# A change to a kernel

A Trainium2 kernel in raw Bass. Each change is traced through the code before it is run; then its result is given, and at the end why.

## The inputs

From the reference program:

~~~python
D_MODEL = 1024
BATCH = 1
SEQ = 512
DEPTH = 1
GRID_W = 64
CTX_LEN = 256
GLA_HEADS = 4
GLA_DK = 64
GLA_DV = 128
GLA_WIDTH = GLA_HEADS * GLA_DV
GATE_RANK = 16
GATE_NORMALIZER = 16.0
CHUNK = 64
POOL_WINDOWS = (2, 4, 8, 16)
POOL_GROUP = 128
POOL_WIDTH = POOL_GROUP * len(POOL_WINDOWS)
MIX_WIDTH = GLA_WIDTH + POOL_WIDTH
Q_COLS = GLA_HEADS * GLA_DK
K_COLS = GLA_HEADS * GLA_DK
V_COLS = GLA_WIDTH
G_COLS = GLA_WIDTH
A_COLS = 2 * GATE_RANK
P_COLS = POOL_WIDTH
OFF_K = Q_COLS
OFF_V = OFF_K + K_COLS
OFF_G = OFF_V + V_COLS
OFF_A = OFF_G + G_COLS
OFF_P = OFF_A + A_COLS
IN_COLS = OFF_P + P_COLS
N_GROUPS = 4
EXPERTS_PER_GROUP = 8
N_EXPERTS = N_GROUPS * EXPERTS_PER_GROUP
TOP_K_INNER = 2
D_EXPERT = 256
EPS = 1e-6
DEPTH_2 = 2
N_A_LAYERS = DEPTH_2 // 2
N_B_LAYERS = DEPTH_2 - N_A_LAYERS
GDN_HEADS = 8
GDN_DK = 128
GDN_DV = 128
GDN_KDIM = GDN_HEADS * GDN_DK
GDN_VDIM = GDN_HEADS * GDN_DV
QKV_DIM = 2 * GDN_KDIM + GDN_VDIM
CONV_WIDTH = 4
SB_HEADS = 8
def setup_inputs(seed=0):
    out = dict(first_inputs(seed))
    for name, value in second_inputs(seed + 1).items():
        if name != "x":
            out[name + "_2"] = value
    return out
def setup_inputs(seed=0):
    import zlib
    import numpy as np
    out = dict(_drawn_inputs(seed))
    spreads = {}
    factors = {'attn_norm_2': 5.377,
     'ffn_norm_2': 5.193,
     'gdn_o_gain_2': 8.0,
     'kv_norm_2': 23.134,
     'k_gain_2': 22.888,
     'sb_q_gain_2': 26.708}
    for name, (base, spread) in spreads.items():
        noise = np.random.default_rng([zlib.crc32(name.encode()), seed]).standard_normal(out[name].shape)
        drawn = base * np.exp(spread * noise) if base else spread * noise
        out[name] = __import__('jax').numpy.asarray(drawn.astype(out[name].dtype))
    for name, factor in factors.items():
        out[name] = (out[name] * factor).astype(out[name].dtype)
    return out
~~~

## The kernel

This version passes the check below. Parts that the changes do not touch are left out, as marked.

~~~python
from contextlib import ExitStack
import numpy as np
import concourse.bass as bass
from concourse import mybir
F32 = mybir.dt.float32
U8 = mybir.dt.uint8
F32R = mybir.dt.float32r
ALU = mybir.AluOpType
ACT = mybir.ActivationFunctionType
AX = mybir.AxisListType
P = 128
D = 1024
KT = D // P
T = 512
TT = T // P
CTX = 256
TA = T + CTX
EPS = 1e-6
SLOTS = 8
NEXP = 32
FF = 2816
FT = FF // P
HEADS = 8
GRID_W = 64
ROWS = T // GRID_W
WINDOWS = (2, 4, 8, 16)
LEVELS = 6
# ... lines 28 to 37 left out
        self.at, n = {}, 0
# ... lines 39 to 47 left out
TABLES = Cols([("ident", P), ("ones", P), ("fold", 2), ("hot", 15), ("incl", P), ("strict", P), ("after", P),
# ... lines 49 to 78 left out
        count = [np.clip(np.arange(n) + hi + 1, 0, n) - np.clip(np.arange(n) - lo, 0, n) for n in (ROWS, GRID_W)]
# ... lines 80 to 88 left out
    blocks, at = [], {}
# ... lines 90 to 101 left out
def flat(ap):
    return ap.rearrange("p a n -> p (a n)")
def program(nc, xT, ctxT, stream, experts, small, params, heads8, wdec, table, windows, outT):
    with ExitStack() as ctx:
        home = {}
# ... lines 107 to 110 left out
        def over(name, shape, dt, below, skip=0):
            return nc.alloc_sbuf_tensor_at(name, shape, dt, offset=home[below] + skip)
        live = []
        def sem(name):
            live.append(nc.alloc_semaphore(name))
            return live[-1]
# ... lines 117 to 122 left out
        ring = sb("ring", [P, SLOTS, 1024])
        ring_lo = over("ring_lo", [P, SLOTS, 1024], F32R, "ring")
        res = sb("res", [P, KT, T])
        hn = sb("hn", [P, KT, T])
        par = sb("par", [P, PARAMS.n])
        tab = sb("tab", [P, TABLES.n])
# ... lines 129 to 131 left out
        ps = ctx.enter_context(nc.psum_tensor("ps", [P, 8, 512], F32))
# ... lines 133 to 137 left out
        ones = tab[:, TABLES["ones"]]
        def col(name, i=0):
            a = PARAMS.at[name][0] + i
            return par[:, a:a + 1]
        block_in = [kept_sem(f"block_in{s}") for s in range(SLOTS)]
        blocks_done = kept_sem("blocks_done")
# ... lines 144 to 199 left out
        def norm(name, src, dst, gain, shift=None, n=T, also=None, loads=None):
# ... lines 201 to 237 left out
        def three(pe, out, w_hi, w_lo, a_hi, a_lo, start, stop):
            pe.matmul(out, w_hi, a_hi, start=start, stop=False)
            pe.matmul(out, w_lo, a_hi, start=False, stop=False)
            return pe.matmul(out, w_hi, a_lo, start=False, stop=stop)
# ... lines 242 to 249 left out
        mix = sb("mix", [P, KT, T], on=mixed)
# ... lines 251 to 258 left out
        SS = sb("SS", [P, 4, 12, P], on=gla)
# ... lines 260 to 266 left out
        h_hi, h_lo = over("h_hi", [P, KT, T], F32R, "SS"), over("h_lo", [P, KT, T], F32R, "hn")
# ... lines 268 to 270 left out
        w_hi, cum = over("in_whi", [P, 2, 1024], F32R, "kstT"), over("cum", [P, TA], F32, "kstT", 8192)
# ... lines 272 to 274 left out
        FIRST = TABLES["hot"].stop
# ... lines 276 to 281 left out
        cs_zero, cs_ready, squared, summed, root, row_kept, mod_turned, mod_ready, gready = (
            sem(n) for n in ("cs_zero", "cs_ready", "squared", "summed", "root", "row_kept", "mod_turned", "mod_ready",
                             "gready"))
        c_squared, c_summed, c_root = (sem(n) for n in ("c_squared", "c_summed", "c_root"))
        x2_in, folded = sem("x2_in"), sem("x_folded")
        h_scaled, h_rounded, h_split, c_scaled, c_rounded, c_split = (
            sem(n) for n in ("h_scaled", "h_rounded", "h_split", "c_scaled", "c_rounded", "c_split"))
        wd_zero, wd_in, wa_rounded, wa_split, w_rounded, w_split = (
            sem(n) for n in ("wd_zero", "wd_in", "wa_rounded", "wa_split", "in_w_rounded", "in_w_split"))
# ... lines 291 to 659 left out
        TILES, STEPS, AHEAD = (4, 5, 0, 3, 1, 2), 11, 3
# ... lines 661 to 664 left out
        sq = over("o_squares", [P, 4, T], F32, "kT")
# ... lines 666 to 675 left out
        OUT_BANK, WIN_BANK, MIX_BANK = (4, 4, 6, 6), (6, 6, 6, 4), (1, 4, 5, 1)
# ... lines 677 to 884 left out
                def gate(t):
                    ve.wait_ge(o_sq, t + 1)
                    ve.scalar_tensor_tensor(oT[:, :, tile_of(t)], oT[:, :, tile_of(t)], col("gla"), gs[:, :, tile_of(t)],
                                            ALU.mult, ALU.mult).then_inc(o_gated, 1)
# ... lines 889 to 923 left out
        def fast_project_out(name, act_in, first_block, gate, next_block, meanwhile=None, places=None):
# ... lines 925 to 931 left out
                    sem(f"{name}_{n}") for n in ("a_rounded", "a_split", "w_rounded", "used", "added"))
# ... lines 933 to 951 left out
                        def round_block(n):
                            b = first_block + n
                            act.wait_ge(block_in[b % SLOTS], 16 * (b // SLOTS + 1))
                            if n >= 2:
                                act.wait_ge(used, n - 1)
                            act.activation(w_hi[:, n % 2, :], ring[:, b % SLOTS, :], ACT.Copy).then_inc(w_rounded, 1)
# ... lines 958 to 964 left out
                        def rest_of_block(n):
                            ve.wait_ge(w_rounded, n + 1)
                            ve.tensor_tensor(w_lo[:, n % 2, :], ring[:, (first_block + n) % SLOTS, :],
                                             w_hi[:, n % 2, :].bitcast(F32), ALU.subtract).then_inc(blocks_done, 1)
# ... lines 969 to 1020 left out
        one = sb("one", [P, 8, TT, 1], on=moe)
# ... lines 1022 to 1048 left out
            sem(f"o_{n}") for n in ("a_rounded", "a_split", "w_rounded", "used", "added"))
# ... lines 1050 to 1064 left out
        sg = sb("sg", [P, 2, 256], on=moe)
# ... lines 1066 to 1315 left out
                def round_block(n):
                    b = BO + n
                    act.wait_ge(block_in[b % SLOTS], 16 * (b // SLOTS + 1))
                    if n >= 2:
                        act.wait_ge(o_used, n - 1)
                    act.activation(o_whi[:, n % 2, :], ring[:, b % SLOTS, :], ACT.Copy).then_inc(o_w_rounded, 1)
# ... lines 1322 to 1435 left out
                def rest_of_block(n):
                    ve.wait_ge(o_w_rounded, n + 1)
                    ve.tensor_tensor(o_wlo[:, n % 2, :], ring[:, (BO + n) % SLOTS, :],
                                     o_whi[:, n % 2, :].bitcast(F32), ALU.subtract).then_inc(blocks_done, 1)
# ... lines 1440 to 1626 left out
        Q = sb("Q", [P, HEADS, T], on=gdn)
        K = sb("K", [P, HEADS, T], on=gdn)
        Z = sb("Z", [P, HEADS, T], on=gdn)
# ... lines 1630 to 1639 left out
        sq = hctx[:, :, :].rearrange("p (u j b) t -> p u j (b t)", u=2, j=2)
        rs = sb("g_rs", [P, 2, 2, T], on=st)
# ... lines 1642 to 1644 left out
        relay, h_rounded, h_split, w_rounded, w_split = (
            sem(n) for n in ("g_relay", "g_h_rounded", "g_h_split", "g_w_rounded", "g_w_split"))
        merged, x_ready, squared_x, mean_sum, rooted_x, inverted_x, inv_out, fin_kept, scaled_x = (
            sem(f"j_{n}") for n in ("merged", "x_ready", "squared", "mean_sum", "rooted",
                                    "inverted", "inv_out", "fin_kept", "scaled"))
# ... lines 1650 to 1653 left out
        (gated_z, conv_step, conved, silued, squared, summed, mean_read, rooted, qk_step, qk_done) = (
            [sem(f"g_{n}{u}") for u in range(2)] for n in
            ("gated_z", "conv_step", "conved", "silued", "squared", "summed", "mean_read", "rooted",
             "qk_step", "qk_done"))
        with nc.Block() as block:
# ... lines 1659 to 1769 left out
                def rest_of_block(t, n):
                    pool.wait_ge(w_rounded, t * 8 + n + 1)
                    s = (BG + n) % SLOTS
                    pool.tensor_tensor(ring_lo[:, s, :], ring[:, s, :], g_w[:, n % 4, :].bitcast(F32), ALU.subtract
                                       ).then_inc(w_split, 1)
# ... lines 1775 to 1787 left out
            def _(act):
                def round_block(t, n):
                    s = (BG + n) % SLOTS
                    act.wait_ge(block_in[s], t * 16 + 16 * ((BG + n) // SLOTS + 1))
                    act.activation(g_w[:, n % 4, :], ring[:, s, :], ACT.Copy).then_inc(w_rounded, 1)
# ... lines 1793 to 1806 left out
                def round_x(t):
                    act.wait_ge(scaled_x, 8 * t + 8)
                    act.activation(inv_fin[:, t * P:(t + 1) * P], ps[:, 6 + t % 2, P:2 * P], ACT.Copy
                                   ).then_inc(fin_kept, 1)
                    for h in range(2):
                        act.activation(part(g_hi, t, h), part(hn, t, h), ACT.Copy).then_inc(h_rounded, 1)
# ... lines 1813 to 1973 left out
        KD = sb("KD", [P, HEADS, T], on=gdn)
# ... lines 1975 to 1985 left out
        S = {n: [sem(f"i_{n}{u}") for u in range(2)] for n in names}
# ... lines 1987 to 1996 left out
        with nc.Block() as block:
# ... lines 1998 to 2015 left out
            def _(pe):
# ... lines 2017 to 2054 left out
                def level(p, lv):
                    last = lv == LEVELS
# ... lines 2057 to 2187 left out
            def _(ve):
# ... lines 2189 to 2204 left out
                def read_products(p, u):
                    at = aT2[p % 2][:, u, :]
# ... lines 2207 to 2210 left out
                    ve.tensor_tensor(at, ps[:, 4 * u, :], at, ALU.mult).then_inc(S["dve"][u], 1)
# ... lines 2212 to 2247 left out
                for part in (difference, decays, read_products, first_level):
                    for u in range(2):
                        part(0, u)
# ... lines 2251 to 2278 left out
                            keep_kd(p + 1, 0)
                        if more and lv == 6:
                            keep_kd(p + 1, 1)
        st.close()
        retire()
        st = gdn.enter_context(ExitStack())
        St = sb("St", [P, HEADS, P], on=st)
        vn = sb("vn", [P, HEADS, P], on=st)
        nrm = sb("on_rows", [P, P], on=st)
        eps = sb("on_eps", [P, 1], on=st)
        sqb, tz = (hctx[:, :, :].rearrange("p a b -> p (a b)")[:, n * D:(n + 1) * D].rearrange("p (h t) -> p h t", t=P)
                   for n in range(2))
        w_hi, w_lo = over("t_whi", [P, 2, 1024], F32R, "KD"), over("t_wlo", [P, 2, 1024], F32R, "KD", 8192)
        a_hi, a_lo = over("gdnout_ahi", [P, KT, T], F32R, "K"), over("gdnout_alo", [P, KT, T], F32R, "Q")
        BGO = STREAM["gdnout"].start
        hot = TABLES["hot"].start + 7
        s_zero, ws_done, vn_done, so_done, sd_done, o_squared, o_kept2 = (
            [sem(f"{n}{g}") for g in range(2)]
            for n in ("s_zero", "ws_done", "vn_done", "so_done", "sd_done", "o_squared", "o_kept2"))
        s_next = [sem(f"s_next{g}") for g in range(2)]
        eps_set, n_sum, n_root, n_inv, a_done, w_rounded, used, added = (
            sem(f"on_{n}") for n in ("eps_set", "sum", "root", "inv", "a_done", "w_rounded", "used", "added"))
        n_back, z_scaled, x_ready, x_rounded, x_split = (
            [sem(f"on_{n}{g}") for g in range(2)] for n in ("back", "z_scaled", "x_ready", "x_rounded", "x_split"))
        def hs(g):
            return slice(4 * g, 4 * g + 4)
        def chunk(n):
            return slice(n * P, (n + 1) * P)
        def four_heads(x):
            return x.rearrange("p (h e) -> p h e", h=4)
        t_places = (over("t_hhi", [P, KT, T], F32R, "St"), over("t_hlo", [P, KT, T], F32R, "Z"),
                    over("t_act", [P, FT, T], F32, "mix"), over("t_sq", [P, KT, T], F32, "hn"),
                    over("t_rs", [P, T], F32, "St", 16384), over("t_ahi", [P, 2, T], F32R, "St", 18432),
                    over("t_alo", [P, 2, T], F32R, "St", 22528))
        PLACES = (4, 5, 6, 7, 0, 1, 2, 3)
        class Part:
            def __init__(self, **made):
                self.tensor, self.scalar, self.vector, self.gpsimd = (
# ... lines 2317 to 2359 stand in the diff
                    for n in PLACES:
# ... lines 2361 to 2497 stand in the diff
                                     ).then_inc(added, 1)
                    if beside is not None and n:
                        beside(ve, n - 1)
            return Part(tensor=tensor, scalar=scalar, vector=vector, gpsimd=gpsimd, scalar_beside=scalar_beside,
                        vector_beside=vector_beside, signals=(row_done, last_row, added))
        def last_heads(row_done, last_row, came):
            (copied, squared, summed, mean_read, rooted, inverted, normed, v_kept, h_rounded, h_split, w_rounded,
             used) = (sem(f"sb_{n}") for n in ("copied", "squared", "summed", "mean_read", "rooted", "inverted",
                                               "normed", "v_kept", "h_rounded", "h_split", "w_rounded", "used"))
            x_squared, x_added, x_summed, x_mean_read, x_eps_set, x_column, x_rooted = (
                sem(f"sb_x_{n}") for n in ("squared", "added", "summed", "mean_read", "eps_set", "column", "rooted"))
            h_hi, h_lo = t_places[0:2]
            kv_hi = over("t_kvhi", [P, KT, T], F32R, "mix")
            dead = home["tab"] + 4 * TABLES["level"].start
            kv_lo = over("t_kvlo", [P, KT, T], F32R, "tab", -(-(dead - 128) // 256) * 256 + 128 - home["tab"])
            sq_x = K
            x_mean = over("sb_mean", [P, T], F32, "St", 16384)
            x_eps = over("sb_eps", [P, 2, T], F32, "St", 18432)
            x_diag = over("sb_diag", [P, TT, P], F32, "St", 22528)
            x_inv = over("sb_inv", [P, TT, 1], F32, "St", 24576)
            sq = hctx[:, :, :].rearrange("p (j b) t -> p j (b t)", b=2)
            roots = [t_places[3][:, n, :] for n in range(8)]
            B2 = STREAM["sbq"].start
            TILES, BLOCKS = 2 * HEADS, 2 * HEADS + KT
            sums_after = {5: range(0, 4), 9: range(4, 8), 13: range(8, 12), 15: range(12, 16)}
            def bank(n):
                return ps[:, PLACES[n % 8], :]
            def tensor(pe):
                def sums(g):
                    for j in range(4):
                        pe.wait_ge(copied, 4 * g + j + 1)
                        pe.wait_ge(squared, 4 * g + j + 1)
                        pe.matmul(bank(4 * g + j), ones, sq[:, j, :], start=True, stop=True
                                  ).then_inc(summed, 1)
                for n in range(TILES):
                    g, j = n // 4, n % 4
                    if j == 2 and g:
# ... lines 2535 to 2540 left out
                    x_hi, x_lo = (h_hi, h_lo) if n < HEADS else (kv_hi, kv_lo)
                    for i, k in enumerate(PLACES if n == 0 else range(KT)):
                        c = slice(k * P, (k + 1) * P)
                        if n in (0, HEADS):
                            pe.wait_ge(h_split, n + i + 1)
                        m = three(pe, bank(n), w_hi[:, n % 2, c], w_lo[:, n % 2, c],
                                  x_hi[:, k, :], x_lo[:, k, :], i == 0, i == KT - 1)
                    m.then_inc(used, 1)
                    if n == 2:
                        pe.wait_ge(x_added, KT - 1)
                        pe.matmul(bank(7), ones, sq_x[:, 0, :], start=True, stop=True).then_inc(x_summed, 1)
                sums(TILES // 4 - 1)
                pe.wait_ge(mean_read, TILES)
                for k in range(KT):
                    pe.wait_ge(blocks_done, B2 + TILES + k + 1)
                    for n in range(8):
                        t, c = n // 2, slice((n % 2) * 512, (n % 2) * 512 + 512)
                        tokens = slice(t * P, (t + 1) * P)
                        m = three(pe, ps[:, n, :], kv_hi[:, k, tokens], kv_lo[:, k, tokens],
                                  w_hi[:, k % 2, c], w_lo[:, k % 2, c], k == 0, k == KT - 1)
                    m.then_inc(used, 1)
            def gpsimd(pool):
                pool.wait_ge(blocks_done, B2)
                for n in range(2):
                    pool.wait_ge(w_rounded, n + 1)
# ... lines 2566 to 2573 left out
            def round_block(act, n):
                s = (B2 + n) % SLOTS
                act.wait_ge(block_in[s], 16 * ((B2 + n) // SLOTS + 1))
                if n == 0:
                    act.wait_ge(row_done, FT - 1)
                if n == 1:
                    act.wait_ge(last_row, KT)
                act.activation(w_hi[:, n % 2, :], ring[:, s, :], ACT.Copy).then_inc(w_rounded, 1)
            def round_tile(act, n):
                k = PLACES[n]
                act.wait_ge(came, n + 1)
                act.activation(h_hi[:, k, :], res[:, k, :], ACT.Copy, scale=col("attn", KT + k)).then_inc(h_rounded, 1)
            def scalar(act):
                def round_kv(part):
                    for k in part:
                        act.activation(kv_hi[:, k, :], res[:, k, :], ACT.Copy, scale=col("kvn", k)
                                       ).then_inc(h_rounded, 1)
                def root(n):
# ... lines 2592 to 2597 left out
                for k in range(KT):
                    act.activation(sq_x[:, k, :], res[:, k, :], ACT.Square).then_inc(x_squared, 1)
                for n in range(BLOCKS):
                    act.wait_ge(used, n + 1)
                    g, j = n // 4, n % 4
                    if n < TILES:
                        dst = (Q if g < 2 else K)[:, n % HEADS, :]
                        act.activation(dst, bank(n), ACT.Copy).then_inc(copied, 1)
# ... lines 2606 to 2609 left out
                    if n < TILES:
                        if g:
                            act.wait_ge(summed, 4 * (g - 1) + j + 1)
                        act.activation(sq[:, j, :], bank(n), ACT.Square).then_inc(squared, 1)
# ... lines 2614 to 2621 left out
            def rest_of_tile(ve, n):
                k = PLACES[n]
                ve.wait_ge(h_rounded, n + 1)
                ve.scalar_tensor_tensor(h_lo[:, k, :], res[:, k, :], col("attn", KT + k), h_hi[:, k, :].bitcast(F32),
                                        ALU.mult, ALU.subtract).then_inc(h_split, 1)
            def vector(ve):
# ... lines 2628 to 2644 left out
                def rest_of_block(n):
                    ve.wait_ge(w_rounded, n + 1)
                    ve.tensor_tensor(w_lo[:, n % 2, :], ring[:, (B2 + n) % SLOTS, :], w_hi[:, n % 2, :].bitcast(F32),
                                     ALU.subtract).then_inc(blocks_done, 1)
                def normalise(n):
                    dst, gain = (Q, col("qgain")) if n < HEADS else (K, col("kgain"))
# ... lines 2651 to 2657 left out
                for n in range(BLOCKS):
# ... lines 2659 to 2668 left out
                    for m in sums_after.get(n, ()):
# ... lines 2670 to 2672 left out
                        which = 0 if m < HEADS else 1
# ... lines 2674 to 2685 left out
        with nc.Block() as block:
# ... lines 2687 to 2752 left out
            def _(ve):
# ... lines 2754 to 2778 left out
                def rest_of_block(n):
                    ve.wait_ge(w_rounded, n + 1)
                    ve.tensor_tensor(w_lo[:, n % 2, :], ring[:, (BGO + n) % SLOTS, :],
                                     w_hi[:, n % 2, :].bitcast(F32), ALU.subtract).then_inc(blocks_done, 1)
# ... lines 2783 to 2796 left out
                last = TT - 1
# ... lines 2798 to 2833 left out
            def _(act):
                def round_block(n):
                    b = BGO + n
                    act.wait_ge(block_in[b % SLOTS], 16 * (b // SLOTS + 1))
                    if n >= 2:
                        act.wait_ge(used, n - 1)
                    act.activation(w_hi[:, n % 2, :], ring[:, b % SLOTS, :], ACT.Copy).then_inc(w_rounded, 1)
                def round_x(n):
                    for g in range(2):
                        act.wait_ge(x_ready[g], n + 1)
                        act.activation(a_hi[:, hs(g), chunk(n)], Q[:, hs(g), chunk(n)], ACT.Copy
                                       ).then_inc(x_rounded[g], 1)
# ... lines 2846 to 2875 left out
        SIDE = ((512, 384), (1024, 256), (896, P))
# ... lines 2877 to 2888 left out
        with nc.Block() as block:
            @block.tensor
            def _(pe):
                def scores(h):
# ... lines 2893 to 2895 left out
                    for a in range(TT):
                        own = slice(a * P, (a + 1) * P)
                        pe.matmul(z[:, own], K[:, h, own], Q[:, h, own], start=a == 0, stop=False,
                                  skip_group_check=True)
                        if a < TT - 1:
                            at, wide = SIDE[a]
                            pe.matmul(z[:, at:at + wide], K[:, h, own], Q[:, h, T - wide:T], start=a < 2, stop=False,
                                      skip_group_check=True)
# ... lines 2904 to 2907 left out
                def rests(h):
                    z = packed_ps(h)
                    def take(x):
                        def one(out, w, at, wide):
# ... lines 2912 to 2925 left out
                def values(h):
# ... lines 2927 to 2930 left out
                    for a in range(TT):
                        own = slice(a * P, (a + 1) * P)
                        m = pe.matmul(out[:, own], V[:, a, h, :], att[:, h % 2, own], start=a == 0, stop=False,
                                      skip_group_check=True)
                        if a < TT - 1:
                            at, wide = SIDE[a]
# ... lines 2937 to 2948 left out
            def _(act):
# ... lines 2950 to 2960 left out
                def weights(h):
                    act.wait_ge(rest_done, h + 1)
                    if h >= 2:
                        act.wait_ge(o_done, h - 1)
                    act.activation(att[:, h % 2, :], packed_ps(h), ACT.Exp).then_inc(att_done, 1)
# ... lines 2966 to 2997 left out
        a_hi, a_lo = over("sbout_ahi", [P, KT, T], F32R, "mix"), over("sbout_alo", [P, KT, T], F32R, "K")
        BSO = STREAM["sbout"].start
        a_rounded, a_split, w_rounded, used, added, stored = (
            sem(f"sbout_{n}") for n in ("a_rounded", "a_split", "w_rounded", "used", "added", "stored"))
        ff1 = feed_forward(1, used, added)
        with nc.Block() as block:
# ... lines 3004 to 3027 left out
            def _(act):
                def round_block(n):
                    b = BSO + n
                    act.wait_ge(block_in[b % SLOTS], 16 * (b // SLOTS + 1))
                    if n >= 2:
                        act.wait_ge(used, n - 1)
                    act.activation(w_hi[:, n % 2, :], ring[:, b % SLOTS, :], ACT.Copy).then_inc(w_rounded, 1)
# ... lines 3035 to 3044 left out
                def rest_of_block(n):
                    ve.wait_ge(w_rounded, n + 1)
                    ve.tensor_tensor(w_lo[:, n % 2, :], ring[:, (BSO + n) % SLOTS, :], w_hi[:, n % 2, :].bitcast(F32),
                                     ALU.subtract).then_inc(blocks_done, 1)
# ... lines 3049 to 3114 left out
~~~

## The check

Each version is built for the chip and then run in the instruction-level simulator with its race detector on. The run must end, and the outputs must be finite and agree with the reference within bounds. A version can fail by a data race, a semaphore race, a deadlock, NaN or inf, wrong values, a read of memory that it has not written, or a refusal by the build. The simulator fills memory that was never written with NaN and refuses most reads of bytes that still belong to an earlier tile. The race detector takes semaphore waits and drains, with what follows from them, as order. Queue order serves between TensorE's matmuls and transposes, except in the row-tile case below; on another engine it does not order a compute instruction's write after an earlier compute instruction's read, whatever the distance. It also counts as data races, when nothing orders them, two engines on one PSUM bank and 32-partition quadrant, reads included; two matmuls from different row tiles of one tiling mode into one bank and quadrant; and two Pool instructions in which different Q7 cores both read or both write the same 16 partitions, the cores being counted from each operand's start partition. A wait on an engine's compute instruction covers its earlier compute instructions. Most reads of SBUF or PSUM bytes last written under another tensor's name are refused, padding included.

## Change 1, to the kernel above

~~~diff
--- before.py
+++ after.py
@@ -2317,43 +2317,92 @@
                     made[n] for n in ("tensor", "scalar", "vector", "gpsimd"))
                 self.scalar_beside, self.vector_beside = made.get("scalar_beside"), made.get("vector_beside")
                 self.signals = made["signals"]
+        HT = T // 2
+        x_first = (over("s_xhi", [P, 4, 4, HT], F32R, "St"), over("s_xlo", [P, 4, 4, HT], F32R, "Z"))
+        x_more = over("s_xmore", [P, 4, 4, HT], F32R, "tab",
+                      -(-(home["tab"] + 4 * TABLES["level"].start - 128) // 256) * 256 + 128 - home["tab"])
+        x_last = over("s_xlast", [P, 2, 4, HT], F32R, "St", 18432)
+        s_w = (over("s_wfirst", [P, 4, 2, 512], F32R, "hn"), over("s_wlast", [P, 3, 2, 512], F32R, "KD"))
+        x_raw = (over("s_xraw", [P, 4, 4, HT], F32, "Z"), over("s_xlraw", [P, 2, 4, HT], F32, "St", 18432),
+                 over("s_xmraw", [P, 4, 4, HT], F32, "tab",
+                      -(-(home["tab"] + 4 * TABLES["level"].start - 128) // 256) * 256 + 128 - home["tab"]))
+        s_raw = (over("s_wfraw", [P, 4, 2, 512], F32, "hn"), over("s_wlraw", [P, 3, 2, 512], F32, "KD"))
+        d_w = over("d_w", [P, 2, 2, 1024], F32R, "hn")
+        s_v = over("s_v", [P, 3, HT], F32, "mix", 4 * FT * T)
         def feed_forward(layer, came_used, came):
-            h_hi, h_lo, act_, sq, rs, a_hi, a_lo = t_places
+            act_, rs, a_hi, a_lo = (t_places[n] for n in (2, 4, 5, 6))
             sg = hctx[:, :, :].rearrange("p (a b) t -> p a (b t)", b=2)
             B0 = STREAM[f"gu{layer}"].start
             B1 = STREAM[f"down{layer}"].start
-            names = ("h_rounded", "h_split", "squared", "added_up", "summed", "root", "w_rounded", "tile_done",
+            names = ("x_ready", "x_formed", "x_rounded", "x_split", "squared", "added_up", "summed", "root",
+                     "formed", "w_rounded", "w_split", "product", "p_copied", "v_made", "u_made", "g_made",
                      "g_scaled", "silu", "u_scaled", "act_ready", "a_rounded", "a_split", "row_done", "last_row",
                      "added")
-            (h_rounded, h_split, squared, added_up, summed, root, w_rounded, tile_done, g_scaled, silu_done,
-             u_scaled, act_ready, a_rounded, a_split, row_done, last_row, added) = (
-                sem(f"ff_{n}{layer}") for n in names)
-            FIRST, TURN = 2, 4
-            turns = (FT - FIRST) // TURN
+            (x_ready, x_formed, x_rounded, x_split, squared, added_up, summed, root,
+             formed, w_rounded, w_split, product, p_copied, v_made, u_made, g_made,
+             g_scaled, silu_done, u_scaled, act_ready, a_rounded, a_split, row_done, last_row,
+             added) = (sem(f"ff_{n}{layer}") for n in names)
+            TURN = 4
+            turns = (FT - 2) // TURN
+            A11, A21S, S2, S3, A12, S4, A22 = range(7)
+            TILES = ((0, 0), (1, 0), (0, 1), (1, 1), (0, 0), (1, 0), (1, 1))
+            X_SPLIT = (1, 4, 5, 6, 7, 8, 9)
+            p1, q_sum, w_sum = (s_v[:, n, :] for n in range(3))
+            def at(count, i, each):
+                return count if i is None else i * (TURN * each) + count
+            def w_of(o, rest):
+                return s_w[0][:, o, rest, :] if o < 4 else s_w[1][:, o - 4, rest, :]
+            def x_hi(o):
+                return x_first[0][:, o, :, :] if o < 4 else x_more[:, o - 4, :, :]
+            def x_lo(o):
+                return x_first[1][:, o, :, :] if o < 4 else x_last[:, o - 4, :, :] if o < 6 else x_more[:, 3, :, :]
+            def x_of(o):
+                return x_raw[0][:, o, :, :] if o < 4 else x_raw[1][:, o - 4, :, :] if o < 6 else x_raw[2][:, 3, :, :]
+            def raw_w(o):
+                return s_raw[0][:, o, 1, :] if o < 4 else s_raw[1][:, o - 4, 1, :]
+            def out_of(p, o):
+                b, h = TILES[o]
+                return ps[:, 2 * (p % 4) + b, h * HT:(h + 1) * HT]
+            def block(n, which, i):
+                b = B0 + 2 * n + which
+                return b % SLOTS, at(16 * (b // SLOTS + 1), i, 4)
+            def weights(n, which, half):
+                return ring[:, (B0 + 2 * n + which) % SLOTS, half * 512:(half + 1) * 512]
             def tensor(pe):
-                def tile(j, bank, i=None):
-                    ahead = 0 if i is None else i * 2 * TURN
-                    pe.wait_ge(blocks_done, ahead + B0 + j + 1)
-                    for k in range(KT):
-                        if j == 0:
-                            pe.wait_ge(h_split, k + 1)
+                def times(p, o, i=None):
+                    if o == 0:
+                        pe.wait_ge(act_ready, at(p + 1, i, 1))
+                    if o in (0, 1):
+                        pe.wait_ge(w_split, at(6 * p + o + 1, i, 6))
+                    if o == 2:
+                        pe.wait_ge(w_split, at(6 * p + 5, i, 6))
+                    if o == 4:
+                        pe.wait_ge(p_copied, at(p + 1, i, 1))
+                    if o == 5:
+                        pe.wait_ge(w_split, at(6 * p + 6, i, 6))
+                        pe.wait_ge(v_made, at(2 * p + 2, i, 2))
+                    if o == 6:
+                        pe.wait_ge(blocks_done, at(B0 + 2 * p + 2, i, 2))
+                        pe.wait_ge(u_made, at(2 * p + 1, i, 2))
+                    for k in range(4):
                         c = slice(k * P, (k + 1) * P)
-                        m = three(pe, ps[:, bank, :], w_hi[:, j % 2, c], w_lo[:, j % 2, c],
-                                  h_hi[:, k, :], h_lo[:, k, :], k == 0, k == KT - 1)
-                    m.then_inc(tile_done, 1)
-                for j in range(3):
-                    tile(j, j)
-                pe.wait_ge(added_up, KT - 1)
-                pe.matmul(ps[:, 7, :], ones, sq[:, 0, :], start=True, stop=True).then_inc(summed, 1)
-                tile(3, 3)
+                        m = three(pe, out_of(p, o), w_of(o, 0)[:, c], w_of(o, 1)[:, c],
+                                  x_hi(o)[:, k, :], x_lo(o)[:, k, :], k == 0 and o < 4, k == 3)
+                    m.then_inc(product, 1)
+                for o in range(7):
+                    pe.wait_ge(x_split, X_SPLIT[o])
+                    times(0, o)
+                    if o == 1:
+                        pe.wait_ge(added_up, KT - 1)
+                        pe.matmul(ps[:, 7, :], ones, sg[:, 0, :], start=True, stop=True).then_inc(summed, 1)
                 with pe.Fori(0, turns) as i:
                     for q in range(TURN):
-                        p = FIRST + q
-                        pe.wait_ge(act_ready, i * TURN + p + 1)
-                        if q == 1:
+                        if q == 2:
                             pe.wait_ge(root, 1)
-                        for half in range(2):
-                            tile(2 * p + half, 2 * (p % 4) + half, i)
+                        for o in range(7):
+                            times(1 + q, o, i)
+                for o in range(7):
+                    times(FT - 1, o)
                 for f in range(FT):
                     pe.wait_ge(blocks_done, B1 + f + 1)
                     pe.wait_ge(a_split, f + 1)
@@ -2361,137 +2410,277 @@
                         if f == 0:
                             pe.wait_ge(act_ready, 4 + (FT - 2 if n >= 4 else FT - 1 if n < 2 else FT))
                         c = slice(n * P, (n + 1) * P)
-                        m = three(pe, ps[:, n, :], w_hi[:, f % 2, c], w_lo[:, f % 2, c],
+                        m = three(pe, ps[:, n, :], d_w[:, f % 2, 0, c], d_w[:, f % 2, 1, c],
                                   a_hi[:, f % 2, :], a_lo[:, f % 2, :], f == 0, f == FT - 1)
                         if f == FT - 1:
                             m.then_inc(last_row, 1)
                     if f < FT - 1:
                         m.then_inc(row_done, 1)
-            def round_block(act, j, i=None):
-                b = B0 + j
-                s, v = b % SLOTS, 16 * (b // SLOTS + 1)
-                act.wait_ge(block_in[s], v if i is None else i * 16 + v)
-                if j < 2:
-                    act.wait_ge(came_used, KT - 1 + j)
-                elif j >= 2 * FT + 2:
-                    act.wait_ge(row_done, j - 2 * FT - 1)
+            def round_down(act, f):
+                b = B1 + f
+                act.wait_ge(block_in[b % SLOTS], 16 * (b // SLOTS + 1))
+                if f < 2:
+                    act.wait_ge(product, 7 * (FT - 1) + 2 * f + 2)
                 else:
-                    act.wait_ge(tile_done, (0 if i is None else i * 2 * TURN) + j - 1)
-                act.activation(w_hi[:, j % 2, :], ring[:, s, :], ACT.Copy).then_inc(w_rounded, 1)
-            def rest_of_block(ve, j, i=None):
-                ve.wait_ge(w_rounded, (0 if i is None else i * 2 * TURN) + j + 1)
-                ve.tensor_tensor(w_lo[:, j % 2, :], ring[:, (B0 + j) % SLOTS, :], w_hi[:, j % 2, :].bitcast(F32),
+                    act.wait_ge(row_done, f - 1)
+                act.activation(d_w[:, f % 2, 0, :], ring[:, b % SLOTS, :], ACT.Copy).then_inc(w_rounded, 1)
+            def rest_of_down(ve, f):
+                ve.wait_ge(w_rounded, 7 * FT + f + 1)
+                ve.tensor_tensor(d_w[:, f % 2, 1, :], ring[:, (B1 + f) % SLOTS, :], d_w[:, f % 2, 0, :].bitcast(F32),
                                  ALU.subtract).then_inc(blocks_done, 1)
             def round_row(act, f):
                 if f >= 2:
                     act.wait_ge(row_done, f - 1)
+                else:
+                    act.wait_ge(product, 7 * (FT - 1) + S4 + 1)
                 act.wait_ge(act_ready, 4 + f + 1)
                 act.activation(a_hi[:, f % 2, :], act_[:, f, :], ACT.Copy).then_inc(a_rounded, 1)
             def rest_of_row(ve, f):
                 ve.wait_ge(a_rounded, f + 1)
                 ve.tensor_tensor(a_lo[:, f % 2, :], act_[:, f, :], a_hi[:, f % 2, :].bitcast(F32),
                                  ALU.subtract).then_inc(a_split, 1)
-            def round_tile(act, k):
+            def raw_of(k):
+                return x_raw[0][:, 0:4:3, k, :] if k < 4 else x_raw[1][:, 0:2, k - 4, :]
+            def scale_tile(act, k):
                 act.wait_ge(came, k + 1)
-                act.activation(h_hi[:, k, :], res[:, k, :], ACT.Copy, scale=col("ffn", 8 * layer + k)
-                               ).then_inc(h_rounded, 1)
+                gain = col("ffn", 8 * layer + k)
+                act.activation(raw_of(k), res[:, k, :].rearrange("p (h t) -> p h t", h=2), ACT.Copy, scale=gain
+                               ).then_inc(x_ready, 1)
+                if k < 4:
+                    act.activation(x_hi(0)[:, k, :], res[:, k, 0:HT], ACT.Copy, scale=gain).then_inc(x_rounded, 1)
             def square_tile(act, k):
-                act.activation(sq[:, k, :], res[:, k, :], ACT.Square).then_inc(squared, 1)
+                if k >= 4:
+                    act.wait_ge(added_up, k - 3)
+                act.activation(sg[:, k and 1 + (k - 1) % 3, :], res[:, k, :], ACT.Square).then_inc(squared, 1)
             def scalar_beside(act, n):
-                round_tile(act, n)
+                scale_tile(act, n)
                 square_tile(act, n)
+            def round_w(act, n, o, i=None):
+                if o == A11:
+                    act.wait_ge(block_in[block(n, 0, i)[0]], block(n, 0, i)[1])
+                if o in (A21S, S2, S3, S4):
+                    act.wait_ge(formed, at(4 * n + (A21S, S2, S3, S4).index(o) + 1, i, 4))
+                if o in (A11, A12, A22) and n:
+                    act.wait_ge(product, at(7 * (n - 1) + o + 1, i, 7))
+                src = {A11: weights(n, 0, 0), A12: weights(n, 0, 1), A22: weights(n, 1, 1)}.get(o)
+                act.activation(w_of(o, 0), raw_w(o) if src is None else src, ACT.Copy
+                               ).then_inc(w_rounded, 1)
+            def copy_first(act, p, i=None):
+                act.wait_ge(product, at(7 * p + 1, i, 7))
+                act.activation(p1, out_of(p, 0), ACT.Copy).then_inc(p_copied, 1)
+            def gate(act, p, i=None):
+                act.wait_ge(g_scaled, at(2 * p + 2, i, 2))
+                act.activation(sg[:, p % 4, :], sg[:, p % 4, :], ACT.Silu).then_inc(silu_done, 1)
             def scalar(act):
-                def gate(p, i=None):
-                    act.wait_ge(g_scaled, (0 if i is None else i * TURN) + p + 1)
-                    act.activation(sg[:, p % 4, :], sg[:, p % 4, :], ACT.Silu).then_inc(silu_done, 1)
-                round_block(act, 0)
+                def round_x(o, formed_, part=slice(0, 4)):
+                    act.wait_ge(x_formed, formed_)
+                    act.activation(x_hi(o)[:, part, :], x_of(o)[:, part, :], ACT.Copy
+                                   ).then_inc(x_rounded, 1)
+                def one_pair(p, i=None):
+                    copy_first(act, p, i)
+                    for o in range(5):
+                        round_w(act, p + 1, o, i)
+                    gate(act, p, i)
+                    for o in range(5, 7):
+                        round_w(act, p + 1, o, i)
+                for o in range(4):
+                    round_w(act, 0, o)
+                round_x(1, 1)
                 scalar_beside(act, KT - 2)
-                round_block(act, 1)
-                scalar_beside(act, KT - 1)
-                for j in range(2, 5):
-                    round_block(act, j)
+                round_x(2, 2, slice(0, 3))
+                scale_tile(act, KT - 1)
+                round_x(2, 5, slice(3, 4))
+                act.wait_ge(came_used, KT)
+                round_w(act, 0, 4)
+                square_tile(act, KT - 1)
+                round_x(3, 7)
+                copy_first(act, 0)
+                round_w(act, 0, 5)
+                round_x(4, 7)
+                round_w(act, 0, 6)
+                round_x(5, 7)
                 act.wait_ge(root, 1)
                 act.activation(rs[:, :], rs[:, :], ACT.Sqrt).then_inc(root, 1)
-                round_block(act, 5)
-                for p in range(FIRST):
-                    gate(p)
-                for f in range(FIRST):
-                    round_row(act, f)
+                round_x(6, 7)
+                for o in range(5):
+                    round_w(act, 1, o)
+                gate(act, 0)
+                for o in range(5, 7):
+                    round_w(act, 1, o)
                 with act.Fori(0, turns) as i:
                     for q in range(TURN):
-                        p = FIRST + q
-                        gate(p, i)
-                        round_block(act, 2 * p + 2, i)
-                        round_block(act, 2 * p + 3, i)
+                        one_pair(1 + q, i)
+                copy_first(act, FT - 1)
+                for f in range(2):
+                    round_down(act, f)
+                for f in range(2):
+                    round_row(act, f)
+                gate(act, FT - 1)
                 for f in range(1, FT):
-                    if f >= FIRST:
+                    if f >= 2:
                         round_row(act, f)
-                    if f + 1 < FT:
-                        round_block(act, 2 * FT + f + 1)
+                    if f + 1 < FT and f + 1 >= 2:
+                        round_down(act, f + 1)
             def gpsimd(pool):
                 pool.wait_ge(squared, 1)
                 for k in range(1, KT):
                     pool.wait_ge(squared, k + 1)
                     if k > 1:
                         pool.wait_ge(added_up, k - 1)
-                    pool.tensor_tensor(sq[:, 0, :], sq[:, 0, :], sq[:, k, :], ALU.add).then_inc(added_up, 1)
-            def rest_of_tile(ve, k):
-                ve.wait_ge(h_rounded, k + 1)
-                ve.scalar_tensor_tensor(h_lo[:, k, :], res[:, k, :], col("ffn", 8 * layer + k),
-                                        h_hi[:, k, :].bitcast(F32), ALU.mult, ALU.subtract
-                                        ).then_inc(h_split, 1)
+                    pool.tensor_tensor(sg[:, 0, :], sg[:, 0, :], sg[:, 1 + (k - 1) % 3, :], ALU.add
+                                       ).then_inc(added_up, 1)
+            def form_x(ve, out, one, two, part):
+                ve.tensor_tensor(x_of(out)[:, part, :], x_of(one)[:, part, :], x_of(two)[:, part, :], ALU.subtract).then_inc(x_formed, 1)
+            def rest_of_x(ve, o, rounded, part=slice(0, 4)):
+                ve.wait_ge(x_rounded, rounded)
+                ve.tensor_tensor(x_lo(o)[:, part, :], x_of(o)[:, part, :],
+                                 x_hi(o)[:, part, :].bitcast(F32), ALU.subtract).then_inc(x_split, 1)
+            def form(ve, n, o, i=None):
+                place = raw_w(o)
+                if o == A21S:
+                    s, v = block(n, 1, i)
+                    ve.wait_ge(block_in[s], v)
+                    if n:
+                        ve.wait_ge(product, at(7 * (n - 1) + A21S + 1, i, 7))
+                    one, two, op = weights(n, 1, 0), weights(n, 1, 1), ALU.add
+                if o == S2:
+                    ve.wait_ge(formed, at(4 * n + 1, i, 4))
+                    if n:
+                        ve.wait_ge(product, at(7 * (n - 1) + S2 + 1, i, 7))
+                    one, two, op = raw_w(A21S), weights(n, 0, 0), ALU.subtract
+                if o == S3:
+                    if n:
+                        ve.wait_ge(product, at(7 * (n - 1) + S3 + 1, i, 7))
+                    one, two, op = weights(n, 0, 0), weights(n, 1, 0), ALU.subtract
+                if o == S4:
+                    ve.wait_ge(formed, at(4 * n + 2, i, 4))
+                    if n:
+                        ve.wait_ge(product, at(7 * (n - 1) + S4 + 1, i, 7))
+                    one, two, op = weights(n, 0, 1), raw_w(S2), ALU.subtract
+                ve.tensor_tensor(place, one, two, op).then_inc(formed, 1)
+            def rest_of_w(ve, n, o, i=None):
+                src = {A11: weights(n, 0, 0), A12: weights(n, 0, 1), A22: weights(n, 1, 1)}.get(o)
+                ve.wait_ge(w_rounded, at(7 * n + o + 1, i, 7))
+                m = ve.tensor_tensor(w_of(o, 1), raw_w(o) if src is None else src,
+                                     w_of(o, 0).bitcast(F32), ALU.subtract)
+                if o == A22:
+                    m.then_inc(blocks_done, 2)
+                else:
+                    m.then_inc(w_split, 1)
             def vector_beside(ve, n):
-                if n:
-                    rest_of_tile(ve, n - 1)
+                if n == 4:
+                    ve.wait_ge(x_ready, 4)
+                    form_x(ve, 1, 3, 0, slice(0, 4))
+                    rest_of_x(ve, 0, 4)
+                if n == KT - 3:
+                    s, v = block(0, 0, None)
+                    ve.wait_ge(block_in[s], v)
+                    for o in (A21S, S2, S3):
+                        form(ve, 0, o)
+                    for o in (A11, A21S, S3):
+                        rest_of_w(ve, 0, o)
                 if n == KT - 2:
-                    rest_of_block(ve, 0)
+                    ve.wait_ge(x_ready, KT - 1)
+                    ve.wait_ge(x_formed, 1)
+                    form_x(ve, 2, 5, 1, slice(0, 3))
+                    form_x(ve, 3, 5, 3, slice(0, 3))
+                    ve.wait_ge(x_formed, 2)
+                    form_x(ve, 6, 4, 2, slice(0, 3))
+                    rest_of_x(ve, 1, 5, slice(0, 3))
+                    rest_of_x(ve, 2, 6, slice(0, 3))
             def vector(ve, beside=None):
-                def scale_gate(p, i=None):
-                    ve.wait_ge(tile_done, (0 if i is None else i * 2 * TURN) + 2 * p + 1)
-                    ve.tensor_tensor(sg[:, p % 4, :], ps[:, 2 * (p % 4), :], rs[:, :], ALU.mult
+                def row_of(p, i, a, b):
+                    return act_[:, p, a:b] if i is None else flat(act_[:, bass.ds(i * TURN + p, 1), a:b])
+                def first_sums(p, i=None):
+                    ve.wait_ge(p_copied, at(p + 1, i, 1))
+                    ve.wait_ge(product, at(7 * p + 3, i, 7))
+                    ve.tensor_tensor(q_sum, p1, out_of(p, 2), ALU.add).then_inc(v_made, 1)
+                    ve.wait_ge(v_made, at(2 * p + 1, i, 2))
+                    ve.tensor_tensor(w_sum, q_sum, out_of(p, 1), ALU.add).then_inc(v_made, 1)
+                def up_late(p, i=None):
+                    ve.wait_ge(v_made, at(2 * p + 2, i, 2))
+                    ve.wait_ge(product, at(7 * p + 4, i, 7))
+                    ve.tensor_tensor(row_of(p, i, HT, T), w_sum, out_of(p, 3), ALU.add).then_inc(u_made, 1)
+                def gate_early(p, i=None):
+                    ve.wait_ge(product, at(7 * p + 5, i, 7))
+                    ve.tensor_tensor(sg[:, p % 4, 0:HT], out_of(p, 0), rs[:, 0:HT], ALU.mult).then_inc(g_scaled, 1)
+                def gate_late(p, i=None):
+                    ve.wait_ge(product, at(7 * p + 6, i, 7))
+                    ve.tensor_tensor(sg[:, p % 4, HT:T], q_sum, out_of(p, 1), ALU.add).then_inc(g_made, 1)
+                    ve.wait_ge(g_made, at(p + 1, i, 1))
+                    ve.tensor_tensor(sg[:, p % 4, HT:T], sg[:, p % 4, HT:T], rs[:, HT:T], ALU.mult
                                      ).then_inc(g_scaled, 1)
-                def row_of(p, i=None):
-                    return act_[:, p, :] if i is None else flat(act_[:, bass.ds(i * TURN + p, 1), :])
-                def scale_up(p, i=None):
-                    ve.wait_ge(tile_done, (0 if i is None else i * 2 * TURN) + 2 * p + 2)
-                    ve.tensor_tensor(row_of(p, i), ps[:, 2 * (p % 4) + 1, :], rs[:, :], ALU.mult
-                                     ).then_inc(u_scaled, 1)
+                def up_early(p, i=None):
+                    ve.wait_ge(product, at(7 * p + 7, i, 7))
+                    ve.tensor_tensor(row_of(p, i, 0, HT), q_sum, out_of(p, 3), ALU.add).then_inc(u_made, 1)
                 def gated(p, i=None):
-                    ahead = 0 if i is None else i * TURN
-                    ve.wait_ge(silu_done, ahead + p + 1)
-                    ve.wait_ge(u_scaled, ahead + p + 1)
-                    ve.tensor_tensor(row_of(p, i), row_of(p, i), sg[:, p % 4, :], ALU.mult
+                    ve.wait_ge(u_made, at(2 * p + 2, i, 2))
+                    ve.tensor_tensor(row_of(p, i, 0, T), row_of(p, i, 0, T), rs[:, :], ALU.mult).then_inc(u_scaled, 1)
+                    ve.wait_ge(silu_done, at(p + 1, i, 1))
+                    ve.wait_ge(u_scaled, at(p + 1, i, 1))
+                    ve.tensor_tensor(row_of(p, i, 0, T), row_of(p, i, 0, T), sg[:, p % 4, :], ALU.mult
                                      ).then_inc(act_ready, 1)
+                def one_pair(p, i=None):
+                    rest_of_w(ve, p + 1, A11, i)
+                    form(ve, p + 1, A21S, i)
+                    first_sums(p, i)
+                    form(ve, p + 1, S2, i)
+                    rest_of_w(ve, p + 1, A21S, i)
+                    up_late(p, i)
+                    form(ve, p + 1, S3, i)
+                    rest_of_w(ve, p + 1, S3, i)
+                    gate_early(p, i)
+                    rest_of_w(ve, p + 1, A12, i)
+                    gate_late(p, i)
+                    form(ve, p + 1, S4, i)
+                    rest_of_w(ve, p + 1, S2, i)
+                    rest_of_w(ve, p + 1, S4, i)
+                    up_early(p, i)
+                    rest_of_w(ve, p + 1, A22, i)
+                    gated(p, i)
                 ve.sem_inc(act_ready, 4)
-                rest_of_tile(ve, KT - 1)
-                for j in range(1, 5):
-                    rest_of_block(ve, j)
+                last = slice(3, 4)
+                ve.wait_ge(x_ready, KT)
+                form_x(ve, 2, 5, 1, last)
+                ve.wait_ge(x_formed, 5)
+                form_x(ve, 6, 4, 2, last)
+                rest_of_x(ve, 1, 5, last)
+                rest_of_x(ve, 2, 7, last)
+                form_x(ve, 3, 5, 3, last)
+                rest_of_w(ve, 0, A12)
+                form(ve, 0, S4)
+                rest_of_w(ve, 0, S2)
+                rest_of_x(ve, 3, 8)
+                rest_of_w(ve, 0, S4)
+                rest_of_x(ve, 4, 9)
                 ve.wait_ge(summed, 1)
                 ve.tensor_scalar(rs[:, :], ps[:, 7, :], 1.0 / D, EPS, ALU.mult, ALU.add).then_inc(root, 1)
+                rest_of_w(ve, 0, A22)
+                rest_of_x(ve, 5, 10)
+                rest_of_x(ve, 6, 11)
                 ve.wait_ge(root, 2)
                 ve.reciprocal(rs[:, :], rs[:, :]).then_inc(root, 1)
                 ve.wait_ge(root, 3)
-                rest_of_block(ve, 5)
-                for p in range(FIRST):
-                    scale_gate(p)
-                    scale_up(p)
-                for p in range(FIRST):
-                    gated(p)
-                for f in range(FIRST):
-                    rest_of_row(ve, f)
+                one_pair(0)
                 with ve.Fori(0, turns) as i:
                     for q in range(TURN):
-                        p = FIRST + q
-                        scale_gate(p, i)
-                        rest_of_block(ve, 2 * p + 2, i)
-                        scale_up(p, i)
-                        rest_of_block(ve, 2 * p + 3, i)
-                        gated(p, i)
+                        one_pair(1 + q, i)
+                p = FT - 1
+                first_sums(p)
+                up_late(p)
+                for f in range(2):
+                    rest_of_down(ve, f)
+                gate_early(p)
+                gate_late(p)
+                for f in range(2):
+                    rest_of_row(ve, f)
+                up_early(p)
+                gated(p)
                 for f in range(1, FT):
-                    if f >= FIRST:
+                    if f >= 2:
                         rest_of_row(ve, f)
-                    if f + 1 < FT:
-                        rest_of_block(ve, 2 * FT + f + 1)
+                    if f + 1 < FT and f + 1 >= 2:
+                        rest_of_down(ve, f + 1)
                 for n, place in enumerate(PLACES):
                     ve.wait_ge(last_row, n + 1)
                     ve.tensor_tensor(res[:, place, :], ps[:, place, :], res[:, place, :], ALU.add
~~~

### Trace

1. Hunks in order.
- Hunk 1, head: new aliases over St, Z, tab, hn, KD, mix: F32R `s_xhi`, `s_xlo`, `s_xmore`, `s_xlast`, `s_wfirst`, `s_wlast`, `d_w`; F32 `s_xraw`, `s_xlraw`, `s_xmraw`, `s_wfraw`, `s_wlraw`, `s_v`.
- Hunk 1, `tensor`: seven half-size products per pair into half-banks of `2*(p%4)+b`; semaphores `w_split`, `x_split`, `product`, `p_copied`, `v_made`, `u_made`; the square sum reads `sg[:, 0, :]` into bank 7.
- Hunk 2: down rows use `d_w`; ScalarE gains `scale_tile`, `round_w`, `round_x`, `copy_first`; squares rotate through `sg` slots 1 to 3; VectorE gains `form_x`, `form`, `rest_of_x`, `rest_of_w` and the sums.

2. Space. Only aliases are added. `s_xhi` is 4·4·256·4 = 16384 bytes at St+0, `rs` covers 16384 to 18432, `s_xlast` 18432 to 26624, the extent that `t_alo` already had. `s_v` starts at 4·22·512 = 45056 past mix, 3072 bytes long. The lines that fix what lies there are left out.

3. Names: does any read meet bytes last written under another name? `form(A21S)` writes `s_wfraw[:,1,1,:]`. `round_w` reads it as `s_wfraw` and writes `s_wfirst[:,1,0,:]`. `form(S2)` reads `raw_w(A21S)` before `rest_of_w(A21S)` in both `vector_beside` and `one_pair`. `rest_of_w` reads `s_wfraw` and writes `s_wfirst` in place, and TensorE reads `s_wfirst`. `form(S4)` reads `raw_w(S2)` before `rest_of_w(S2)` in both orders. On the x side, raw 0 is read by `form_x(1,3,0)` before `rest_of_x(0)`. Raw 1 columns 0:3 are read before `rest_of_x(1, 0:3)`, column 3 before `rest_of_x(1, last)`. Raws 3, 4 and 5 are read by all forms before their rests. In program order every read finds its own name.

4. Is the write of `rest_of_w(A21S)` ordered after the read of the same bytes by `form(S2)` on VectorE? First in `vector_beside`, n = KT-3 = 5, pair 0:
- `form(A21S)` raises `formed` to 1.
- `form(S2)` waits `formed >= 1`, reads `raw_w(A21S)` = hn slot [1,1], raises to 2.
- `form(S3)` has no wait at n = 0, raises to 3.
- `rest_of_w(A11)` waits `w_rounded >= 1`. ScalarE's `round_w(0, A11)` waits only on `block_in`.
- `rest_of_w(A21S)` waits `ve.wait_ge(w_rounded, at(7 * n + o + 1, i, 7))` = 2 and writes `w_of(1, 1)` = `s_wfirst[:,1,1,:]`, the bytes of `raw_w(A21S)`.
- Increment 2 of `w_rounded` is `round_w(0, A21S)`, which waited `formed >= 4n + 0 + 1` = 1. That covers `form(A21S)` only, not `form(S2)`.

Could an earlier ScalarE wait cover it? Before it ScalarE ran `scalar_beside` for earlier tiles, with waits on `came` up to 6 at most. If `came` is raised on VectorE as in the printed `then_inc(added, 1)` followed by `beside(ve, n - 1)`, `beside(5)` follows the seventh add, and 6 lies before it. The caller is partly left out, so the steady loop is traced next, where all lines are printed.

5. `one_pair(0)`, n = 1. VectorE order: `rest_of_w(A11)`, `form(A21S)` (formed 5), `first_sums`, `form(S2)` (waits `formed >= 5` and `product >= 3`, reads `raw_w(A21S)`, raises to 6), then `rest_of_w(ve, p + 1, A21S, i)` with the single wait `w_rounded >= 9`. Increment 9 is `round_w(1, A21S)`, which waits `formed >= 5`. ScalarE's earlier waits, `product >= 1`, `block_in`, `x_formed >= 7` and `root >= 1` among them, were all raised before `form(S2)` is issued. So the in-place subtract overwrites slot [1,1] with no wait that reaches `formed` = 6. The check does not accept VectorE queue order for a write after an earlier read. Middle trip i = 2, q = 0: n counts as 2+8, `form(S2)` raises `formed` to 42, the rest waits `w_rounded >= 72`, whose producer waited `formed >= 41`. Last pair, n = 21: 86 against 85. The gap recurs on every trip: an unordered write after read.

6. The twin case, `form(S4)` reading `raw_w(S2)` and then `rest_of_w(S2)`. For n = 1 the rest waits `w_rounded >= 7+2+1` = 10, from `round_w(1, S2)`, which waited `formed >= 6`. `form(S4)` is increment 8. It is not covered either; for pair 0 the numbers are 3, 2 and 4. A second race of the same kind.

7. The x side. `form_x(ve, 1, 3, 0, ...)` reads raw 0 and raises `x_formed` to 1. `rest_of_x(ve, 0, 4)` follows at once, waits `x_rounded >= 4` and writes `s_xlo[:,0]` over raw 0. The four increments come from `scale_tile` k < 4, which waits only on `came`. Nothing reaches `x_formed` = 1, and this pair sits at n = 4 of `vector_beside`, earlier than step 4. In `vector`, `rest_of_x(1, 5, last)` does follow `wait_ge(x_formed, 5)`, which covers the read of raw 1 column 3. `rest_of_x(2, 7, last)` follows form 6 with only `x_formed >= 5` behind `x_rounded` 7, another gap.

8. Counts: can a wait starve first? `x_formed` runs 1; 2, 3, 4; 5, 6, 7. `x_rounded` runs 4, then 5 to 11 through seven `round_x` calls. `x_split` reaches 1, 2, 3, 4 (o=1 whole), 5, 6, 7, 8, 9, matching `X_SPLIT`. `w_split` order A11, A21S, S3, A12, S2, S4 gives 1, 2, 5 (covers o = 2, 3, 4) and 6. `blocks_done` gains 2 per pair, so B0+44 = B1. Pairs: 0, then 5·4 = 20, then 21. `added_up >= k-3` for k = 4 to 7 is met by GpSimd adds 1 to 4. No cycle appears before the accesses of steps 4 and 7.

9. PSUM. o=0 starts bank 2p, o=1 starts bank 2p+1, o=2 restarts bank 2p and clears its bits. o=4 with `start=False` then overwrites half 0 of that bank, and `gate_early` reads it without adding `p1`, so the first product may be missing from the gate there. Likewise o=3 clears the bits under o=5. Also `copy_first` reads bank 2p after `product >= 7p+1`, while o=2 writes the same bank with no wait on `p_copied`, and `first_sums` reads `out_of(p, 1)` while o=3 may write that bank. These are bank conflicts and possible wrong values, met later than step 7.

10. Operands. Each VectorE sum has one PSUM input, GpSimd touches SBUF only, and shapes agree ([P,2,256] in `scale_tile`, [P,512] weights). No refusal shows in the printed lines.

11. Weighing. The write-after-read gaps of steps 4 to 7 on VectorE hold on every schedule, because no wait chain links the pairs; the earliest is `rest_of_x(ve, 0, 4)` after `form_x(1, 3, 0)`. The PSUM conflicts of step 9 are of the same class and come later. A foreign-name read in left-out code ranks below these. The forecast is a data race.

Verdict before the run: it fails with a data race (chance of passing: 3 in 100).

### Result

The version failed with a data race.

~~~text
PsumBankConflict: PSUM bank conflict (core 0): PE WRITE(ps) and the earlier Activation READ(ps) both use PSUM bank 0, partitions 0-31, and nothing orders them: the earlier instruction is Activation instruction #662 and engine PE is only synchronized with Activation instructions through #660.
Prior Instruction I-12056 : ACT Activation wait:S[ff_product0]>=1 out=[dt.float32@s_v_8453_set:[[768, 128], [1, 256]]] in=[dt.float32@ps_set:[[4096, 128], [1, 256]], 0, 1, 0] func=ActivationFunctionType.Copy  update:S[ff_p_copied0]++1
Current Instruction I-9053 :  PE Matmult wait:S[ff_w_split0]>=5 out=[dt.float32@ps_set+256:[[4096, 128], [1, 256]]] in=[dt.float32r@s_xhi_8441_set+2048:[[4096, 128], [1, 256]], dt.float32r@s_wfirst_8445_set+2048:[[4096, 128], [1, 128]]] start_tensor_calc=True stop_tensor_calc=False tile_size=(128, 128) tile_position=(0, 0) 
~~~

## Trying a fix

Step 9 found it: the Matmult is product 2 of pair 0 (`ff_w_split0` >= 5), the Activation its `copy_first` (`ff_product0` >= 1), both in bank 0. Order every drain before the bank's next write, add products outside PSUM, and close the gaps of steps 4 to 7.

~~~diff
--- before.py
+++ after.py
@@ -2376,17 +2376,18 @@
                         pe.wait_ge(w_split, at(6 * p + o + 1, i, 6))
                     if o == 2:
+                        pe.wait_ge(p_copied, at(p + 1, i, 1))
                         pe.wait_ge(w_split, at(6 * p + 5, i, 6))
-                    if o == 4:
-                        pe.wait_ge(p_copied, at(p + 1, i, 1))
+                    if o == 3:
+                        pe.wait_ge(v_made, at(2 * p + 2, i, 2))
                     if o == 5:
                         pe.wait_ge(w_split, at(6 * p + 6, i, 6))
-                        pe.wait_ge(v_made, at(2 * p + 2, i, 2))
+                        pe.wait_ge(u_made, at(3 * p + 2, i, 3))
                     if o == 6:
                         pe.wait_ge(blocks_done, at(B0 + 2 * p + 2, i, 2))
-                        pe.wait_ge(u_made, at(2 * p + 1, i, 2))
+                        pe.wait_ge(g_made, at(2 * p + 2, i, 2))
                     for k in range(4):
                         c = slice(k * P, (k + 1) * P)
                         m = three(pe, out_of(p, o), w_of(o, 0)[:, c], w_of(o, 1)[:, c],
-                                  x_hi(o)[:, k, :], x_lo(o)[:, k, :], k == 0 and o < 4, k == 3)
+                                  x_hi(o)[:, k, :], x_lo(o)[:, k, :], k == 0, k == 3)
                     m.then_inc(product, 1)
                 for o in range(7):
@@ -2562,4 +2563,6 @@
                 src = {A11: weights(n, 0, 0), A12: weights(n, 0, 1), A22: weights(n, 1, 1)}.get(o)
                 ve.wait_ge(w_rounded, at(7 * n + o + 1, i, 7))
+                if o in (A21S, S2):
+                    ve.wait_ge(formed, at(4 * n + (2 if o == A21S else 4), i, 4))
                 m = ve.tensor_tensor(w_of(o, 1), raw_w(o) if src is None else src,
                                      w_of(o, 0).bitcast(F32), ALU.subtract)
@@ -2572,4 +2575,5 @@
                     ve.wait_ge(x_ready, 4)
                     form_x(ve, 1, 3, 0, slice(0, 4))
+                    ve.wait_ge(x_formed, 1)
                     rest_of_x(ve, 0, 4)
                 if n == KT - 3:
@@ -2588,4 +2592,5 @@
                     form_x(ve, 6, 4, 2, slice(0, 3))
                     rest_of_x(ve, 1, 5, slice(0, 3))
+                    ve.wait_ge(x_formed, 4)
                     rest_of_x(ve, 2, 6, slice(0, 3))
             def vector(ve, beside=None):
@@ -2602,18 +2607,24 @@
                     ve.wait_ge(product, at(7 * p + 4, i, 7))
                     ve.tensor_tensor(row_of(p, i, HT, T), w_sum, out_of(p, 3), ALU.add).then_inc(u_made, 1)
+                    ve.tensor_tensor(row_of(p, i, 0, HT), q_sum, out_of(p, 3), ALU.add).then_inc(u_made, 1)
                 def gate_early(p, i=None):
                     ve.wait_ge(product, at(7 * p + 5, i, 7))
-                    ve.tensor_tensor(sg[:, p % 4, 0:HT], out_of(p, 0), rs[:, 0:HT], ALU.mult).then_inc(g_scaled, 1)
+                    ve.tensor_tensor(sg[:, p % 4, 0:HT], p1, out_of(p, 0), ALU.add).then_inc(g_made, 1)
+                    ve.wait_ge(g_made, at(2 * p + 1, i, 2))
+                    ve.tensor_tensor(sg[:, p % 4, 0:HT], sg[:, p % 4, 0:HT], rs[:, 0:HT], ALU.mult
+                                     ).then_inc(g_scaled, 1)
                 def gate_late(p, i=None):
                     ve.wait_ge(product, at(7 * p + 6, i, 7))
-                    ve.tensor_tensor(sg[:, p % 4, HT:T], q_sum, out_of(p, 1), ALU.add).then_inc(g_made, 1)
-                    ve.wait_ge(g_made, at(p + 1, i, 1))
+                    ve.tensor_tensor(sg[:, p % 4, HT:T], w_sum, out_of(p, 1), ALU.add).then_inc(g_made, 1)
+                    ve.wait_ge(g_made, at(2 * p + 2, i, 2))
                     ve.tensor_tensor(sg[:, p % 4, HT:T], sg[:, p % 4, HT:T], rs[:, HT:T], ALU.mult
                                      ).then_inc(g_scaled, 1)
                 def up_early(p, i=None):
                     ve.wait_ge(product, at(7 * p + 7, i, 7))
-                    ve.tensor_tensor(row_of(p, i, 0, HT), q_sum, out_of(p, 3), ALU.add).then_inc(u_made, 1)
+                    ve.wait_ge(u_made, at(3 * p + 2, i, 3))
+                    ve.tensor_tensor(row_of(p, i, 0, HT), row_of(p, i, 0, HT), out_of(p, 3), ALU.add
+                                     ).then_inc(u_made, 1)
                 def gated(p, i=None):
-                    ve.wait_ge(u_made, at(2 * p + 2, i, 2))
+                    ve.wait_ge(u_made, at(3 * p + 3, i, 3))
                     ve.tensor_tensor(row_of(p, i, 0, T), row_of(p, i, 0, T), rs[:, :], ALU.mult).then_inc(u_scaled, 1)
                     ve.wait_ge(silu_done, at(p + 1, i, 1))
@@ -2646,4 +2657,5 @@
                 form_x(ve, 6, 4, 2, last)
                 rest_of_x(ve, 1, 5, last)
+                ve.wait_ge(x_formed, 6)
                 rest_of_x(ve, 2, 7, last)
                 form_x(ve, 3, 5, 3, last)
~~~

Each product now waits for the previous reader of its bank and starts its own group; the sums that PSUM was to keep come from `p1`, `w_sum` and the activation row. `u_made` counts three a pair and `g_made` two, and every new wait is met by an earlier instruction of its queue or by one already free to run. The risk left is space or a foreign name under `s_v` and the `tab` aliases, set by left-out lines. Chance of passing: 62 in 100.

The patched version passed the check.

The pass confirms that ordering the drains removes the reported conflict; the patched version was not run on a chip. The patch cures the fault. It gives up accumulation in PSUM from one product to the next, and the overlap of products 2 to 6 with earlier readers of their banks (product 4 stands behind product 3's wait in the queue). It adds two VectorE operations per pair. The `formed` and `x_formed` waits may be more order than needed.

## Why change 1 failed

Two engines must be kept apart per bank and quadrant, even on disjoint columns, as the Trainium skill says in "PSUM — Partial Sum Buffer". A chip is harmed when the two overlap in time, with a collision error and wrong reads. Before the change each tile filled a whole bank, VectorE read it only behind `tile_done`, and `act_ready` held the bank's next tile back until that pair was gated. The change put products 0 and 2 of a pair into the two halves of one bank. Product 2 waited only for its operands, so nothing ordered it after `copy_first`.

The trace in hindsight. The forecast of a data race held, but the ranking rested on a wrong cause. Step 9's "met later than step 7" is right in time. Step 11's "come later" fails against step 5 and the later pairs of step 6, where `form(S2)` waits for product 2 to finish. The error was step 11's, and step 6's where it says "a second race": they took VectorE pairs that run before product 2 for races that the check would report. The waits and counts that steps 4, 6 and 7 give for those pairs hold. VectorE raises `w_split` to 5 after the pairs of steps 4 and 6 (pair 0) and step 7, so they had run unreported. Step 5's counts (41/42/72, 85/86) recount correctly, and no printed wait links the pairs of steps 4 to 7. Step 7 missed one more such pair, `rest_of_x(ve, 2, 6, slice(0, 3))` after the first `form_x(ve, 6, 4, 2, ...)`. Step 9 missed three bank conflicts: product 4 against the read of product 2 in `first_sums`, product 5 against `up_late`, and product 6 against `gate_late`. Each write of the VectorE pairs of steps 4 to 7 uses another alias than the read, and whether that spared them no run shows. The patched version adds waits there, so its pass does not tell whether they were needed. Step 4 leaned on a left-out caller.

To carry over. When a change lets two matmul groups share a PSUM bank in the same partition quadrant, check that a chain of waits orders every ScalarE or VectorE access to that bank and quadrant against every matmul into it, whichever columns each one uses. Check also whether the second `start=True` clears bits that a later accumulation needs.
